# Reordering of the Strassen feed-forward block boundary: weight-quarter loads and quarter spills on the sync queue, hidden-part copies on ScalarE, hidden-part differences and product evacuation on VectorE

A Trainium2 kernel in raw Bass, reviewed for correctness before it was run.

## The reference

~~~python
import jax, jax.numpy as jnp
from jax import lax
import numpy as np
D_MODEL = 1024
BATCH = 1
SEQ = 1024
DEPTH = 2
DEC_BATCH = 8
DEC_SEQ = 4
PAST_LEN = 4096
PAGE_SIZE = 128
N_HEADS = 8
NOPE_DIM = 64
ROPE_DIM = 32
V_DIM = 64
Q_LORA = 256
KV_LORA = 128
MLA_WIDTH = N_HEADS * V_DIM
GM_GROUPS = 8
GM_HEAD_DIM = 64
GM_WIDTH = GM_GROUPS * GM_HEAD_DIM
CHUNK = 128
IN_WIDTH = Q_LORA + KV_LORA + ROPE_DIM + 2 * GM_WIDTH
D_FF = 4 * D_MODEL
ROPE_THETA = 10000.0
EPS = 1e-6
Q_BLOCK = 128
ATTN_SCALE = (NOPE_DIM + ROPE_DIM) ** -0.5
NEG_INF = -1e30
kernel_name = "hybrid_mla_chunk_gmlp_decode_step"
def rmsnorm(x, g):
    xf = x.astype(jnp.float32)
    y = xf * lax.rsqrt(jnp.mean(xf * xf, axis=-1, keepdims=True) + EPS)
    return (y * g.astype(jnp.float32)).astype(x.dtype)
def rope(x, pos):
    half = ROPE_DIM // 2
    freqs = ROPE_THETA ** (-jnp.arange(half, dtype=jnp.float32) / half)
    ang = pos.astype(jnp.float32)[:, None] * freqs[None, :]
    cos = jnp.cos(ang)[None, :, None, :]
    sin = jnp.sin(ang)[None, :, None, :]
    x1 = x[..., :half].astype(jnp.float32)
    x2 = x[..., half:].astype(jnp.float32)
    out = jnp.concatenate([x1 * cos - x2 * sin, x2 * cos + x1 * sin], axis=-1)
    return out.astype(x.dtype)
def project(h, pos, w_in, q_norm, w_uq, kv_norm, w_uk, v_norm):
    z = jnp.einsum('btd,de->bte', h, w_in)
    s1 = Q_LORA
    s2 = s1 + KV_LORA
    s3 = s2 + ROPE_DIM
    s4 = s3 + GM_WIDTH
    q_lat, c_kv, k_pe, u, v = jnp.split(z, [s1, s2, s3, s4], axis=-1)
    q = jnp.einsum('btr,rhe->bthe', rmsnorm(q_lat, q_norm), w_uq)
    q_nope, q_pe = q[..., :NOPE_DIM], q[..., NOPE_DIM:]
    q_pe = rope(q_pe, pos)
    q_abs = jnp.einsum('bthn,chn->bthc', q_nope, w_uk)
    c_kv = rmsnorm(c_kv, kv_norm)
    k_pe = rope(k_pe[:, :, None, :], pos)[:, :, 0, :]
    v = rmsnorm(v, v_norm)
    return q_abs, q_pe, c_kv, k_pe, u, v
def latent_attention(q_abs, q_pe, c_kv, k_pe, q_pos, k_pos, w_uv):
    s = (jnp.einsum('bqhc,bkc->bhqk', q_abs, c_kv, preferred_element_type=jnp.float32)
         + jnp.einsum('bqhr,bkr->bhqk', q_pe, k_pe, preferred_element_type=jnp.float32)) * ATTN_SCALE
    mask = k_pos[None, :] <= q_pos[:, None]
    s = jnp.where(mask[None, None], s, NEG_INF)
    p = jax.nn.softmax(s, axis=-1).astype(c_kv.dtype)
    o_lat = jnp.einsum('bhqk,bkc->bqhc', p, c_kv)
    o = jnp.einsum('bqhc,chv->bqhv', o_lat, w_uv)
    return o.reshape(o.shape[0], o.shape[1], MLA_WIDTH)
def prompt_attention(q_abs, q_pe, c_kv, k_pe, w_uv):
    B, T = q_abs.shape[0], q_abs.shape[1]
    nb = T // Q_BLOCK
    qa = q_abs.reshape(B, nb, Q_BLOCK, N_HEADS, KV_LORA).transpose(1, 0, 2, 3, 4)
    qp = q_pe.reshape(B, nb, Q_BLOCK, N_HEADS, ROPE_DIM).transpose(1, 0, 2, 3, 4)
    k_pos = jnp.arange(T, dtype=jnp.int32)
    def one_block(args):
        qa_b, qp_b, i = args
        q_pos = i * Q_BLOCK + jnp.arange(Q_BLOCK, dtype=jnp.int32)
        return latent_attention(qa_b, qp_b, c_kv, k_pe, q_pos, k_pos, w_uv)
    o = lax.map(one_block, (qa, qp, jnp.arange(nb, dtype=jnp.int32)))
    return o.transpose(1, 0, 2, 3).reshape(B, T, MLA_WIDTH)
def chunk_gating(u, v, w_s, b_s):
    B, T = u.shape[0], u.shape[1]
    n_chunks = -(-T // CHUNK)
    pad = n_chunks * CHUNK - T
    vp = jnp.pad(v, ((0, 0), (0, pad), (0, 0))).reshape(B, n_chunks, CHUNK, GM_GROUPS, GM_HEAD_DIM)
    w = w_s * jnp.tril(jnp.ones((CHUNK, CHUNK), dtype=w_s.dtype))
    mixed = jnp.einsum('gij,bnjgd->bnigd', w, vp) + b_s.T[None, None, :, :, None]
    mixed = mixed.reshape(B, n_chunks * CHUNK, GM_WIDTH)[:, :T]
    return u * mixed
def trunk_layer(x, pos, attend, nm_pre, nm_post, w_in, q_norm, w_uq, kv_norm, w_uk, w_uv,
                v_norm, w_s, b_s, w_out, nf_pre, nf_post, w_up, w_down):
    h = rmsnorm(x, nm_pre)
    q_abs, q_pe, c_kv, k_pe, u, v = project(h, pos, w_in, q_norm, w_uq, kv_norm, w_uk, v_norm)
    a_out = attend(q_abs, q_pe, c_kv, k_pe, w_uv)
    g_out = chunk_gating(u, v, w_s, b_s)
    mix = jnp.einsum('bte,ed->btd', jnp.concatenate([a_out, g_out], axis=-1), w_out)
    x = x + rmsnorm(mix, nm_post)
    hf = jnp.einsum('btd,df->btf', rmsnorm(x, nf_pre), w_up)
    f = jnp.einsum('btf,fd->btd', jnp.square(jax.nn.relu(hf)), w_down)
    x = x + rmsnorm(f, nf_post)
    return x, c_kv, k_pe, v
def setup_inputs(seed: int = 0) -> dict:
    key = jax.random.key(seed)
    ks = jax.random.split(key, 24)
    n_pages = PAST_LEN // PAGE_SIZE
    n_phys = (DEC_BATCH * n_pages * 5) // 4
    f32 = jnp.float32
    def nrm(k, shape, scale=1.0):
        return jax.random.normal(k, shape, f32) * scale
    def gain(k, shape):
        return 1.0 + 0.1 * jax.random.normal(k, shape, f32)
    page_table = jax.random.permutation(ks[4], n_phys)[:DEC_BATCH * n_pages]
    page_table = page_table.reshape(DEC_BATCH, n_pages).astype(jnp.int32)
    return {
        "x_prompt": nrm(ks[0], (BATCH, SEQ, D_MODEL)),
        "x_sample": nrm(ks[1], (DEC_BATCH, DEC_SEQ, D_MODEL)),
        "cache_kv_latent": nrm(ks[2], (DEPTH, n_phys, PAGE_SIZE, KV_LORA)),
        "cache_k_rope": nrm(ks[3], (DEPTH, n_phys, PAGE_SIZE, ROPE_DIM)),
        "page_table": page_table,
        "norm_mix_pre": gain(ks[5], (DEPTH, D_MODEL)),
        "norm_mix_post": gain(ks[6], (DEPTH, D_MODEL)),
        "w_in": nrm(ks[7], (DEPTH, D_MODEL, IN_WIDTH), D_MODEL ** -0.5),
        "q_norm": gain(ks[8], (DEPTH, Q_LORA)),
        "w_uq": nrm(ks[9], (DEPTH, Q_LORA, N_HEADS, NOPE_DIM + ROPE_DIM), Q_LORA ** -0.5),
        "kv_norm": gain(ks[10], (DEPTH, KV_LORA)),
        "w_uk": nrm(ks[11], (DEPTH, KV_LORA, N_HEADS, NOPE_DIM), KV_LORA ** -0.5),
        "w_uv": nrm(ks[12], (DEPTH, KV_LORA, N_HEADS, V_DIM), KV_LORA ** -0.5),
        "v_norm": gain(ks[13], (DEPTH, GM_WIDTH)),
        "w_spatial": nrm(ks[14], (DEPTH, GM_GROUPS, CHUNK, CHUNK), CHUNK ** -0.5),
        "b_spatial": gain(ks[15], (DEPTH, GM_GROUPS, CHUNK)),
        "w_out": nrm(ks[16], (DEPTH, MLA_WIDTH + GM_WIDTH, D_MODEL), (MLA_WIDTH + GM_WIDTH) ** -0.5),
        "norm_ffn_pre": gain(ks[17], (DEPTH, D_MODEL)),
        "norm_ffn_post": gain(ks[18], (DEPTH, D_MODEL)),
        "w_ff_up": nrm(ks[19], (DEPTH, D_MODEL, D_FF), D_MODEL ** -0.5),
        "w_ff_down": nrm(ks[20], (DEPTH, D_FF, D_MODEL), D_FF ** -0.5),
    }
def reference(x_prompt, x_sample, cache_kv_latent, cache_k_rope, page_table,
              norm_mix_pre, norm_mix_post, w_in, q_norm, w_uq, kv_norm, w_uk, w_uv,
              v_norm, w_spatial, b_spatial, w_out, norm_ffn_pre, norm_ffn_post,
              w_ff_up, w_ff_down):
    B, T = x_prompt.shape[0], x_prompt.shape[1]
    DB, DT = x_sample.shape[0], x_sample.shape[1]
    past_len = page_table.shape[1] * PAGE_SIZE
    pos_prompt = jnp.arange(T, dtype=jnp.int32)
    pos_sample = past_len + jnp.arange(DT, dtype=jnp.int32)
    xp, xs = x_prompt, x_sample
    ckv_p, kpe_p, ckv_s, kpe_s, v_s = [], [], [], [], []
    for l in range(DEPTH):
        weights = (norm_mix_pre[l], norm_mix_post[l], w_in[l], q_norm[l], w_uq[l], kv_norm[l],
                   w_uk[l], w_uv[l], v_norm[l], w_spatial[l], b_spatial[l], w_out[l],
                   norm_ffn_pre[l], norm_ffn_post[l], w_ff_up[l], w_ff_down[l])
        xp, c_p, k_p, _ = trunk_layer(xp, pos_prompt, prompt_attention, *weights)
        past_c = cache_kv_latent[l][page_table].reshape(DB, past_len, KV_LORA)
        past_k = cache_k_rope[l][page_table].reshape(DB, past_len, ROPE_DIM)
        k_pos = jnp.arange(past_len + DT, dtype=jnp.int32)
        def sample_attention(q_abs, q_pe, c_kv, k_pe, w_uv_l, past_c=past_c, past_k=past_k, k_pos=k_pos):
            keys_c = jnp.concatenate([past_c, c_kv], axis=1)
            keys_k = jnp.concatenate([past_k, k_pe], axis=1)
            return latent_attention(q_abs, q_pe, keys_c, keys_k, pos_sample, k_pos, w_uv_l)
        xs, c_s, k_s, vrows = trunk_layer(xs, pos_sample, sample_attention, *weights)
        ckv_p.append(c_p.reshape(B, T // PAGE_SIZE, PAGE_SIZE, KV_LORA))
        kpe_p.append(k_p.reshape(B, T // PAGE_SIZE, PAGE_SIZE, ROPE_DIM))
        ckv_s.append(c_s)
        kpe_s.append(k_s)
        v_s.append(vrows)
    new_kv_latent_prompt = jnp.stack(ckv_p, axis=0)
    new_k_rope_prompt = jnp.stack(kpe_p, axis=0)
    new_kv_latent_sample = jnp.stack(ckv_s, axis=0)
    new_k_rope_sample = jnp.stack(kpe_s, axis=0)
    new_chunk_v_sample = jnp.stack(v_s, axis=0)
    return (xp, xs, new_kv_latent_prompt, new_k_rope_prompt, new_kv_latent_sample, new_k_rope_sample, new_chunk_v_sample)
_drawn_inputs = setup_inputs
def setup_inputs(seed=0):
    import zlib
    import numpy as np
    out = dict(_drawn_inputs(seed))
    spreads = {}
    factors = {'cache_k_rope': 4.425, 'q_norm': 5.904}
    for name, (base, spread) in spreads.items():
        noise = np.random.default_rng([zlib.crc32(name.encode()), seed]).standard_normal(out[name].shape)
        drawn = base * np.exp(spread * noise) if base else spread * noise
        out[name] = __import__('jax').numpy.asarray(drawn.astype(out[name].dtype))
    for name, factor in factors.items():
        out[name] = (out[name] * factor).astype(out[name].dtype)
    return out
~~~

## The kernel before

This version passed the check below.

Parts that the change does not touch are left out, as marked.

~~~python
from contextlib import ExitStack
import numpy as np
import concourse.bass as bass
from concourse import mybir
F32 = mybir.dt.float32
F32R = mybir.dt.float32r
I32 = mybir.dt.int32
ALU = mybir.AluOpType
ACT = mybir.ActivationFunctionType
AX = mybir.AxisListType
P = 128
D = 1024
KD = D // P
DEPTH = 2
SEQ = 1024
DB, DT = 8, 4
NS = DB * DT
TOK = SEQ + NS
NG, GW = 3, TOK // 3
NB = SEQ // P
HEADS, NOPE, ROPE, VD = 8, 64, 32, 64
QL, CL = 256, 128
GM = 512
GROUPS = 8
FF = 4096
FB = 8
PAST, PAGE = 4096, 128
PAGES = PAST // PAGE
N_PHYS = DB * PAGES * 5 // 4
SCALE = float((NOPE + ROPE) ** -0.5)
NEG = -1e30
EPS = 1e-6
TW = 1024
NX = KD * NG
Z_Q, Z_C, Z_K, Z_V, Z_U, NZ = 0, 2, 3, 4, 8, 12
UNITS_IN, UNITS_Q, UNITS_OUT, UNITS_UP, UNITS_DOWN = NZ, 8, KD, 4, KD
TILES_Q = 2
T_OUT = NZ + TILES_Q
TILES_LAYER = T_OUT + KD + FB * 8
SB = FB - 1
RB = SB - 1
N_DN, N_BODY, N_END = 6, 12, 9
OPS_STREAM = T_OUT - 2 + KD + 2 + N_DN + 1 + RB * N_BODY + N_END
RAW_TILES = T_OUT - 4 + KD + 4 + 4
UNITS_LAYER = UNITS_IN + UNITS_OUT + UNITS_UP + UNITS_DOWN
HB, HW = TOK // 2, TOK // 4
TURN = (0, 3, 2, 1)
PRODUCTS = [(2, 1, (2, 2), True, (1, 1)), (0, 2, (3, 5), False, (0, 1)), (1, 0, (1, 1), True, (0, 0)),
            (0, 3, (6, 6), False, (0, 1)), (1, 1, (7, 7), False, (1, 1)), (0, 2, (8, 8), False, (1, 0)),
            (1, 0, (9, 9), True, (0, 0))]
PH = 4
HIDS, HIDS_BODY = 9, 7
UPS = [(2, 0, 1, 1, True), (0, 0, 0, 0, True), (1, 1, 1, 0, False), (0, 0, 1, 1, False),
       (1, 1, 0, 1, True), (0, 1, 1, 0, False), (1, 0, 1, 0, False)]
UH = 2 * len(UPS)
T_1, T_2, B_22, T_3, T_4 = range(5)
G_MIX_PRE, G_MIX_POST, G_FFN_PRE, G_FFN_POST, G_Q, G_C, G_V, NGAIN = 0, 8, 16, 24, 32, 34, 35, 39
C_TRIG, C_ID, C_TRI, C_TRIL, C_NEW, C_WD = 0, TOK, TOK + P, TOK + 2 * P, TOK + 3 * P, TOK + 3 * P + 2 * NS
C_ROW = C_WD + NS
C_ALL = C_ROW + 1
QUADS, QB = DB // 4, 4
CHUNKS = PAST // 512
STEPS = QUADS * CHUNKS
CBUFS = 3
PAIRS = HEADS // 2
KQ = NOPE + ROPE
EARLY = 3
JOBS = [(u, j) for u in range(PAIRS) for j in ([0, 7, 1, 6, 2, 5, 3, 4] if u < PAIRS - 1 else [4, 3, 5, 2, 6, 1, 7, 0])]
HALVES = 2 * len(JOBS)
K_AT = {19: (2, 0), 23: (2, 1), 35: (3, 0), 39: (3, 1)}
# ... lines 71 to 95 left out
RING, RING_AT = ring_table()
RING_ACT = sum(row[1] == "act" for row in RING)
RING_DVE = len(RING) - RING_ACT
# ... lines 99 to 126 left out
def build(nc, xT, wst, gains, pre, wuq, wuk, wuv, wsp, bsp, cache_c, cache_k, pages, consts,
          yT, o_cp, o_kp, o_cs, o_ks, o_vs, x_spill):
    with ExitStack() as ctx:
        def sb(name, shape, dt=F32):
            return ctx.enter_context(nc.sbuf_tensor(name, shape, dt))
        def sem(name):
            return ctx.enter_context(nc.semaphore(name))
        with nc.sbuf_tensor("x2", [P, KD, TOK], F32) as x2:
            pass
        with nc.sbuf_tensor("free_a", [P, 4 * TOK], F32) as free_a:
            pass
        hh = sb("hh", [P, KD, TOK], F32R)
        with nc.sbuf_tensor("free_b", [P, 4 * TOK], F32) as free_b:
            pass
        with nc.sbuf_tensor("hl_raw", [P, KD, TOK], F32) as hl_raw:
            pass
        hl = sb("hl", [P, KD, TOK], F32R)
        with nc.sbuf_tensor("x", [P, KD, TOK], F32) as x:
            pass
        with nc.sbuf_tensor("scratch", [P, KD * TOK], F32) as scr:
# ... lines 147 to 149 left out
        with nc.sbuf_tensor("z_low", [P, 10 * TOK], F32) as z_low:
            with nc.sbuf_tensor("zw", [P, 2, TOK], F32R) as zw:
# ... lines 152 to 161 left out
        with nc.sbuf_tensor("cw", [P, 2, TOK], F32R) as cw:
# ... lines 163 to 175 left out
        hq = nc.dram_tensor("h_quarters", (5, 2, P, 4 * HB), F32, kind="Internal").ap()
        tq = nc.dram_tensor("t_quarters", (2, P, 4 * HB), F32, kind="Internal").ap()
# ... lines 178 to 220 left out
        psum = ctx.enter_context(nc.psum_tensor("psum", [P, 8, 512], F32))
        ps = [psum[:, i, :] for i in range(8)]
        S = {}
# ... lines 224 to 239 left out
        SQ_TILES = 1 + 0 + 3 + 5 + 7 + 3 + 7
# ... lines 241 to 321 left out
        h_sq = count("h_sq", 4 * FB)
        h_sum = count("h_sum", 5 + 4 * RB)
        dn_q = count("dn_q", 64 * SB)
        dn_a11 = count("dn_a11", 32 * SB)
        dn_a12 = count("dn_a12", 32 * SB)
        up_q = count("up_q", 64 * SB)
        up_a11 = count("up_a11", 32 * SB)
# ... lines 329 to 339 left out
        hq1_out = count("hq1_out", 80)
        hq3_out = count("hq3_out", 112)
        xa_in = count("xa_in", 32)
        xb_in = count("xb_in", 32)
        xq_new = count("xq_new", 4)
        tr_dve = count("tr_dve", 3)
        tr_pool = count("tr_pool", 1)
        t_hi = count("t_hi", 4)
        t_lo = count("t_lo", 4)
        dn_full = count("dn_full", 28 * SB)
        dn_free = count("dn_free", 28 * SB)
# ... lines 351 to 383 left out
        def up_banks(st, u):
            return psum[:, up_bank(st, u):up_bank(st, u) + 2, 0:HW]
        def part_of(m, kh, nh):
            return m[:, 4 * kh:4 * kh + 4, HB * nh:HB * nh + HB]
        def rinv_of(half, n):
# ... lines 389 to 404 left out
        def _(sp):
# ... lines 406 to 412 left out
            for l in range(DEPTH):
# ... lines 414 to 446 left out
                sp.wait_ge(x_stored.sem, at.value(x_stored))
                sp.wait_ge(hl_new.sem, at.value(hl_new))
                sp.wait_ge(acc_full.sem, at.value(acc_full))
                sp.dma_start(ws, wsp[l]).then_inc(gate_in.sem, 16)
# ... lines 451 to 526 left out
                                 x[:, :, cols(g)]).then_inc(x_stored.sem, 16)
                sp.dma_start(gpre[:, :], pre[l]).then_inc(pre_in.sem, 16)
                base = T_OUT - TILES_Q + KD
                def quarter_in(dst, tile, row, col, done, after=None):
                    src = [wst[l, tile + (2 * row + e)] for e in range(2)]
                    if after is not None:
                        splits(after)
                    for e in range(2):
                        sp.dma_start(dst[:, TW // 2 * e:TW // 2 * e + TW // 2],
                                     src[e][:, TW // 2 * col:TW // 2 * col + TW // 2]).then_inc(done.sem, 16)
                def splits(n):
                    sp.wait_ge(split.sem, at.value(split, n))
                def keep(t, kh, done):
                    for n, m in enumerate((hh, hl)):
                        sp.dma_start(flat(hq[t, n]), part_of(m, kh, 1).bitcast(F32)).then_inc(done.sem, 16)
                    at.step(done, 32)
                sp.wait_ge(root_full.sem, at.whole(root_full, 7))
                down0, up1 = base + 4, base + 8
                quarter_in(a21, down0, 1, 0, dn_q)
                quarter_in(a22, down0, 1, 1, dn_q)
                quarter_in(a11, down0, 0, 0, dn_a11)
                quarter_in(a12, down0, 0, 1, dn_a12)
                splits(0)
                quarter_in(u22, up1, 1, 1, up_q)
                splits(1)
                quarter_in(u21, up1, 1, 0, up_q)
                sp.wait_ge(hl_new.sem, at.whole(hl_new, KD))
                keep(B_22, 1, hq3_out)
                xs = x_spill.rearrange("k p t -> p k t")
                at.step(x_stored, 48)
                sp.wait_ge(x_stored.sem, at.value(x_stored))
                sp.wait_ge(acc_full.sem, at.whole(acc_full, UNITS_IN - 2 + UNITS_OUT + UNITS_UP))
                sp.wait_ge(hq3_out.sem, at.value(hq3_out))
                sp.dma_start(part_of(hl_raw, 0, 1), part_of(xs, 0, 0)).then_inc(xa_in.sem, 16)
                sp.dma_start(part_of(x2, 0, 1), part_of(xs, 0, 1)).then_inc(xa_in.sem, 16)
                sp.dma_start(part_of(hl_raw, 1, 1), part_of(xs, 1, 1)).then_inc(xb_in.sem, 16)
                sp.dma_start(part_of(x2, 1, 1), part_of(xs, 1, 0)).then_inc(xb_in.sem, 16)
                sp.wait_ge(tr_dve.sem, at.value(tr_dve, 2))
                sp.dma_start(flat(tq[0]), part_of(x2, 0, 1)).then_inc(hq1_out.sem, 16)
                at.step(hq1_out, 16)
                splits(4)
                quarter_in(u11, up1, 0, 0, up_a11)
                sp.wait_ge(t_lo.sem, at.value(t_lo, 1))
                keep(T_1, 0, hq1_out)
                splits(6)
                quarter_in(u12, up1, 0, 1, up_a12)
                sp.wait_ge(tr_pool.sem, at.value(tr_pool, 1))
                sp.dma_start(flat(tq[1]), part_of(x2, 1, 1)).then_inc(hq3_out.sem, 16)
                at.step(hq3_out, 16)
                sp.wait_ge(t_lo.sem, at.value(t_lo, 2))
                keep(T_2, 1, hq3_out)
                at.step(split, N_DN + 1)
                def weights_of(tile, again, first):
                    quarter_in(a22, tile + 4, 1, 1, dn_q, 0)
                    quarter_in(a21, tile + 4, 1, 0, dn_q)
                    quarter_in(a11, tile + 4, 0, 0, dn_a11, 2)
                    quarter_in(a12, tile + 4, 0, 1, dn_a12, 3)
                    if first:
                        sp.wait_ge(t_lo.sem, at.value(t_lo, 3))
                        keep(T_3, 1, hq3_out)
                    quarter_in(u22, tile + 8, 1, 1, up_q, 5)
                    if first:
                        sp.wait_ge(t_lo.sem, at.value(t_lo, 4))
                        keep(T_4, 0, hq1_out)
                    quarter_in(u21, again, 1, 0, up_q, 6)
                    quarter_in(u11, tile + 8, 0, 0, up_a11, 9)
                    quarter_in(u12, tile + 8, 0, 1, up_a12, 11)
                    at.step(split, N_BODY)
                weights_of(up1, up1 + 8, True)
                with sp.Fori(0, RB - 1) as i:
                    at.enter(i, {split: N_BODY})
                    weights_of(i * 8 + (base + 16), (i + 1) * 8 + (base + 16), False)
                    at.leave(RB - 1)
                for t in range(4):
# ... lines 601 to 609 left out
                if l < DEPTH - 1:
                    sp.wait_ge(hid_l.sem, at.whole(hid_l, hid_l.per))
                    for u in range(2):
                        sp.dma_start(nxt[u], wst[l + 1, u]).then_inc(nxt_in.sem, 16)
                sp.dma_start(x2[:, :, :], x_spill.rearrange("k p t -> p k t")).then_inc(x_loaded.sem, 16)
                at.step(x_new, NX)
                at.done()
# ... lines 617 to 640 left out
        def _(pool):
# ... lines 642 to 646 left out
            for l in range(DEPTH):
# ... lines 648 to 705 left out
                def block_parts():
                    low_one(1, u21)
                    sum_3(u21, u22)
                    sum_1(a21, a22, dn_q, up_full, 2)
                    low_elsewhere()
                    low_elsewhere()
                    sum_2(a21, a11, dn_a11)
                    low_one(0, u21)
                    sum_4(s4, a12, a21, dn_a12)
                    low_elsewhere()
                    at.step(up_full, UH)
                    low_one(0, s4)
                    low_one(1, a11)
                    sum_1(u21, u22, up_q, dn_full, PH)
                    low_one(0, a21)
                    sum_3(a21, a22)
                    low_one(1, a21)
                    low_one(0, a22)
                    next_ups()
                    low_one(1, a12)
                    at.step(dn_full, 28)
                    last_sum()
# ... lines 728 to 779 left out
                taken_elsewhere()
                sum_1(a21, a22, dn_q)
                sum_2(a21, a11, dn_a11)
                pool.wait_ge(split.sem, at.value(split, -1))
                sum_4(s4, a12, a21, dn_a12, False)
                split_one(0, s4)
                split_one(1, a11)
                sum_1(u21, u22, up_q, dn_full, PH)
                low_one(0, a21)
                sum_3(a21, a22)
                low_one(1, a21)
                low_one(0, a22)
                low_one(1, a12)
                at.step(dn_full, 28)
                pool.wait_ge(tr_dve.sem, at.value(tr_dve, 3))
                pool.wait_ge(xq_new.sem, at.value(xq_new, 4))
                pool.tensor_tensor(part_of(x2, 1, 1), part_of(x2, 1, 1), part_of(hl_raw, 1, 1),
                                   ALU.subtract).then_inc(tr_pool.sem, 1)
                next_ups()
                last_sum()
                block_parts()
                with pool.Fori(0, RB - 1) as i:
                    at.enter(i, {split: N_BODY, wfree: N_BODY, dn_hi: N_BODY, dn_full: 28, up_full: UH, dn_q: 64, dn_a11: 32,
                                 dn_a12: 32, up_q: 64, up_a11: 32, up_a12: 32})
                    block_parts()
                    at.leave(RB - 1)
# ... lines 806 to 819 left out
        def _(act):
# ... lines 821 to 863 left out
            def next_h(gain):
# ... lines 865 to 869 left out
                high_h(range(EARLY, KD), gain)
            def f_squares(two):
                at.step(fsq_free)
                act.wait_ge(fsq_free.sem, at.value(fsq_free, -2))
                act.activation(f_slot[at.k.get(fsq_full, 0) % 2], two, ACT.Square).then_inc(fsq_full.sem, 1)
                at.step(fsq_full)
            def high_w(s, raw_value, free_value):
# ... lines 877 to 898 left out
            for l in range(DEPTH):
# ... lines 900 to 904 left out
                for first, n in ((Z_Q, 2), (Z_C, 1), (Z_V, 4)):
# ... lines 906 to 908 left out
                    if first == Z_Q:
                        act.wait_ge(x_stored.sem, at.value(x_stored))
                        act.wait_ge(hl_new.sem, at.value(hl_new))
                    if first == Z_C:
                        act.wait_ge(qz_new.sem, at.value(qz_new, 1))
# ... lines 914 to 1091 left out
                next_h(gn[:, G_FFN_PRE:G_FFN_PRE + KD])
                act.wait_ge(hl_new.sem, at.whole(hl_new, KD))
                at.step(x_stored, 48)
                act.wait_ge(x_stored.sem, at.value(x_stored))
# ... lines 1096 to 1099 left out
                def high_hid(t, ks, src):
                    act.activation(hid_of(t, hidh)[:, ks, :], src[:, ks, :], ACT.Copy).then_inc(hid_h.sem, 1)
                    at.step(hid_h)
                def high_sum(t, ks, done, src):
                    at.step(h_sum)
                    act.wait_ge(h_sum.sem, at.value(h_sum))
                    if done:
                        act.wait_ge(dn_full.sem, at.value(dn_full, done))
# ... lines 1108 to 1111 left out
                def hidden_parts(ups):
                    at.step(wfree, ups)
                    both, one, two = slice(0, 2), slice(0, 1), slice(1, 2)
                    squared(0)
                    squared(1)
                    act.drain()
                    high_hid(0, both, b11)
                    high_sum(1, both, 0, b12)
                    squared(2)
                    act.drain()
                    high_hid(2, one, b22)
                    squared(3)
                    act.drain()
                    high_hid(2, two, b22)
                    high_sum(3, one, 0, b12)
                    high_sum(3, two, 0, b12)
                    gained(hl_raw, 0, 1, 0, xa_in)
                    gained(x2, 0, 1, 0, xa_in)
                    high_sum(1, both, PH, b11)
                    at.step(s2_new)
                    act.wait_ge(s2_new.sem, at.value(s2_new))
                    high_down(0, 3, a21)
                    gained(hl_raw, 1, 1, 1, xb_in)
                    high_sum(2, both, 2 * PH, b12)
                    gained(x2, 1, 1, 1, xb_in)
                    at.step(s3_new)
                    act.wait_ge(s3_new.sem, at.value(s3_new))
                    high_down(1, 4, a21)
                    act.wait_ge(dn_full.sem, at.value(dn_full, 3 * PH))
                    high_hid(0, both, b21)
                    high_down(0, 5, a22)
                    high_t(0, 1, hq1_out, 16)
                    high_down(1, 6, a12)
                    at.step(up_a11, 32)
                    act.wait_ge(up_a11.sem, at.value(up_a11))
                    high_down(0, 7, u11)
                    at.step(dn_full, 28)
                    at.step(dn_a11, 32)
                    at.step(wfree, N_DN + 1)
                    high_t(1, 0, hq3_out, 48)
                def gained(src, kh, nh, gains_at, loaded):
                    act.wait_ge(loaded.sem, at.whole(loaded, 32))
                    for k in range(4):
# ... lines 1155 to 1158 left out
                def high_t(kh, n, stored, so_far):
                    if stored is not None:
                        act.wait_ge(stored.sem, at.whole(stored, so_far))
                    act.activation(part_of(hh, kh, 1), part_of(hl_raw, kh, 1), ACT.Copy).then_inc(t_hi.sem, 1)
                def load(t, kh, done, free):
                    act.wait_ge(up_full.sem, at.value(up_full, free))
                    for n, m in enumerate((hh, hl)):
                        act.dma_start(part_of(m, kh, 1).bitcast(F32), flat(hq[t, n])).then_inc(done.sem, 16)
                    at.step(done, 32)
                def load_raw(t, kh, done, free):
                    act.wait_ge(up_full.sem, at.value(up_full, free))
                    act.dma_start(part_of(hl_raw, kh, 1), flat(tq[t])).then_inc(done.sem, 16)
                    at.step(done, 16)
                def copies(f, st, row, half):
# ... lines 1173 to 1175 left out
                def new_sum(s):
                    at.step(s)
                    act.wait_ge(s.sem, at.value(s))
                def weight(n, src):
                    high_down(n % 2, n, src)
                def square_of(part):
# ... lines 1182 to 1184 left out
                def first_half(first, stored=True):
                    new_sum(s2_new)
                    weight(1, u21)
                    copies(0, 1, 1, 1)
                    if first:
                        act.wait_ge(hq1_out.sem, at.whole(hq1_out, 48))
                    load(B_22, 0, hq1_in, 2)
                    copies(1, 0, 0, 0)
                    new_sum(s4_new)
                    weight(2, us4)
                    copies(2, 0, 0, 1)
                    if first:
                        act.wait_ge(hq3_out.sem, at.whole(hq3_out, 80))
                        load_raw(0, 1, hq3_in, 6)
                    else:
                        load(T_3, 1, hq3_in, 6)
                    at.step(up_a12, 32)
                    act.wait_ge(up_a12.sem, at.value(up_a12))
                    weight(3, u12)
                    if first:
                        load_raw(1, 0, hq1_in, 8)
# ... lines 1206 to 1209 left out
                    new_sum(s3_new)
                    weight(4, u21)
                    square_of(b12)
                def both_halves(first):
                    both = slice(0, 2)
                    first_half(first)
                    if first:
                        act.wait_ge(hq1_in.sem, at.value(hq1_in))
                        high_t(0, 3, None, 0)
                    weight(5, u22)
                    square_of(b11)
                    high_sum(1, both, 0, b12)
                    if first:
                        act.wait_ge(hq3_out.sem, at.whole(hq3_out, 112))
                    load(T_2, 1, hq3_in, 12)
                    new_sum(s4_new)
                    weight(6, s4)
                    square_of(b22)
                    act.drain()
                    high_hid(2, both, b22)
                    high_hid(0, both, b11)
                    if first:
                        act.wait_ge(hq1_out.sem, at.whole(hq1_out, 80))
                    load(T_1, 0, hq1_in, 14)
                    at.step(dn_a11, 32)
                    act.wait_ge(dn_a11.sem, at.value(dn_a11))
                    weight(7, a11)
                    square_of(b21)
                    high_sum(3, both, 0, b12)
                    high_sum(1, both, PH, b11)
                    new_sum(s2_new)
                    weight(8, a21)
                    high_sum(2, both, 2 * PH, b12)
                    new_sum(s3_new)
                    weight(9, a21)
                    act.wait_ge(dn_full.sem, at.value(dn_full, 3 * PH))
                    high_hid(0, both, b21)
                    weight(10, a22)
                    weight(11, a12)
                    at.step(up_a11, 32)
                    act.wait_ge(up_a11.sem, at.value(up_a11))
                    weight(12, u11)
                    at.step(up_full, UH)
                    at.step(dn_full, 28)
                    at.step(wfree, N_BODY)
                at.step(wfree, T_OUT - 2 + KD)
                hidden_parts(2)
                both_halves(True)
                with act.Fori(0, RB - 1) as i:
                    at.enter(i, {act_new: 4, hid_h: HIDS_BODY, h_sum: 4, dn_full: 28, up_full: UH, s2_new: 2, s3_new: 2, s4_new: 2,
                                 wfree: N_BODY, up_a11: 32, up_a12: 32, dn_a11: 32, hq1_in: 96, hq3_in: 64})
                    both_halves(False)
                    at.leave(RB - 1)
                def last_hid(row, half, part):
                    act.drain()
                    act.activation(hidh[:, 2 * row:2 * row + 2, HB * half:HB * half + HB], part, ACT.Copy).then_inc(hid_h.sem, 1)
                    at.step(hid_h)
                first_half(False)
                last_hid(0, 1, b12)
                weight(5, u22)
                for row, half, part in ((0, 0, b11), (1, 1, b22), (1, 0, b21)):
                    square_of(part)
                    last_hid(row, half, part)
# ... lines 1273 to 1320 left out
        def _(dve):
# ... lines 1322 to 1348 left out
            for k in range(KD):
                dve.wait_ge(hh_new.sem, k + 1)
                dve.scalar_tensor_tensor(out=hl[:, k, :], in0=x[:, k, :], scalar=gpre[:, k:k + 1],
                                         in1=hh[:, k, :].bitcast(F32), op0=ALU.mult,
                                         op1=ALU.subtract).then_inc(hl_new.sem, 1)
            dve.wait_ge(s_first, 144)
            for l in range(DEPTH):
# ... lines 1356 to 1378 left out
                def after_f(g, pairs, done=True):
                    for _ in range(pairs):
                        two = f_slot[at.k.get(fsq_full, 0) % 2]
                        at.step(fsq_full)
                        dve.wait_ge(fsq_full.sem, at.value(fsq_full))
                        for u in range(2):
                            dve.drain()
                            ins = dve.tensor_tensor(sacc[:, cols(g)], sacc[:, cols(g)], two[:, u, :], ALU.add)
                        ins.then_inc(fsq_free.sem, 1)
                    if done:
                        finish_sums()
                def low_h(ks, gain):
                    for k in ks:
                        at.step(hh_new)
                        dve.wait_ge(hh_new.sem, at.value(hh_new))
                        dve.scalar_tensor_tensor(out=hl[:, k, :], in0=x[:, k, :], scalar=gain[:, k:k + 1],
                                                 in1=hh[:, k, :].bitcast(F32), op0=ALU.mult,
                                                 op1=ALU.subtract).then_inc(hl_new.sem, 1)
                        at.step(hl_new)
                def by_root(g, h):
                    if h == 0:
# ... lines 1400 to 1413 left out
                if l:
                    at.k[hh_new] = at.k[hl_new] = EARLY - KD
                at.step(small_in, 16)
                dve.wait_ge(small_in.sem, at.value(small_in))
# ... lines 1418 to 1700 left out
                def parts_of(first, second=False):
                    def ups_of():
# ... lines 1703 to 1709 left out
                        for u in range(2):
                            added(4, 1, 0, 0, u)
                        relu_of(b11, 0)
                        if second:
                            low_t(0)
# ... lines 1715 to 1717 left out
                        squares_done(2)
                        less(b12, b12, b11, both).then_inc(h_sum.sem, 1)
                        added(5, 0, 1, 1, 1)
                        relu_of(b22, 1)
# ... lines 1722 to 1736 left out
                    def squares_done(n):
                        at.step(h_sq, n)
                        dve.wait_ge(h_sq.sem, at.value(h_sq))
                    def less(out, a, b, ks):
                        return dve.tensor_tensor(out[:, ks, :], a[:, ks, :], b[:, ks, :], ALU.subtract)
                    def low(t, ks, src):
                        at.step(hid_h)
                        dve.wait_ge(hid_h.sem, at.value(hid_h))
                        dve.tensor_tensor(hid_of(t, hidl)[:, ks, :], src[:, ks, :], hid_of(t, hidh)[:, ks, :].bitcast(F32),
                                          ALU.subtract).then_inc(hid_l.sem, 1)
                    def take(f, units):
                        i, half = PRODUCTS[f][4]
                        for u in units:
                            at.step(dn_full)
                            dve.wait_ge(dn_full.sem, at.value(dn_full))
                            part = quarter(4 * i + u, half)
                            if first and (i, half) not in [product[4] for product in PRODUCTS[:f]]:
                                ins = dve.tensor_copy(part, dn_banks(u))
                            else:
                                ins = dve.tensor_tensor(part, dn_banks(u), part, ALU.add)
                            ins.then_inc(dn_free.sem, 1)
                    both, one, two = slice(0, 2), slice(0, 1), slice(1, 2)
                    if not first:
                        ups_of()
                        less(b12, b22, b12, both).then_inc(h_sum.sem, 1)
                        take(0, TURN)
                        low(0, both, b11)
                        dve.drain()
                        low(3, both, b12)
                        take(1, TURN)
                        less(b11, b12, b11, both).then_inc(h_sum.sem, 1)
                        squares_done(1)
                        less(b12, b21, b12, both).then_inc(h_sum.sem, 1)
                        take(2, TURN)
                        low(1, both, b11)
                        take(3, TURN)
                        low(2, both, b12)
                        take(4, TURN)
                        low(0, both, b21)
                        take(5, TURN)
                        take(6, TURN)
                        dve.drain()
                        return
                    relu(0)
                    relu(1)
                    low_h(range(EARLY, KD), gn[:, G_FFN_PRE:G_FFN_PRE + KD])
                    low_w(1, at.whole(w_hi, 5))
                    dve.drain()
                    squares_done(2)
                    less(b12, b12, b11, both).then_inc(h_sum.sem, 1)
                    low(0, both, b11)
                    low(1, both, b12)
                    relu(2)
                    low(2, one, b22)
                    relu(3)
                    squares_done(1)
                    less(b12, b22, b12, one).then_inc(h_sum.sem, 1)
                    take(0, TURN[:2])
                    low(2, two, b22)
                    take(0, TURN[2:])
                    low(3, one, b12)
                    take(1, TURN[:2])
                    less(b11, b12, b11, one)
                    dve.drain()
                    less(b12, b21, b12, one)
                    squares_done(1)
                    less(b12, b22, b12, two).then_inc(h_sum.sem, 1)
                    low(3, two, b12)
                    dve.drain()
                    less(b11, b12, b11, two).then_inc(h_sum.sem, 1)
                    take(1, TURN[2:])
                    low(1, both, b11)
                    less(b12, b21, b12, two).then_inc(h_sum.sem, 1)
                    take(2, TURN)
                    raw_t(2, part_of(hl_raw, 0, 1), part_of(x2, 0, 1), part_of(hl_raw, 0, 1))
                    low(2, both, b12)
                    take(3, TURN[:2])
                    raw_t(3, part_of(x2, 0, 1), part_of(hl_raw, 1, 1), part_of(x2, 0, 1))
                    take(3, TURN[2:])
                    raw_t(3, part_of(hl_raw, 1, 1), part_of(hl_raw, 1, 1), part_of(hl_raw, 0, 1))
                    low(0, both, b21)
                    take(4, TURN)
                    take(5, TURN[:2])
                    low_t(0)
                    take(5, TURN[2:])
                    take(6, TURN)
                    dve.drain()
                    low_t(1)
                    at.step(dn_hi, 5)
                def low_weight(n, src):
                    dve.wait_ge(dn_hi.sem, at.value(dn_hi, n))
                    dve.tensor_tensor(wl[:, n % 2, :], src, wh[:, n % 2, :].bitcast(F32),
                                      ALU.subtract).then_inc(split.sem, 1)
                def raw_t(n, out, left, right):
                    dve.wait_ge(xq_new.sem, at.whole(xq_new, n))
                    dve.drain()
                    dve.tensor_tensor(out, left, right, ALU.subtract).then_inc(tr_dve.sem, 1)
                def low_t(kh):
                    at.step(t_hi)
                    dve.wait_ge(t_hi.sem, at.value(t_hi))
                    dve.tensor_tensor(part_of(hl, kh, 1), part_of(hl_raw, kh, 1), part_of(hh, kh, 1).bitcast(F32),
                                      ALU.subtract).then_inc(t_lo.sem, 1)
                def added(f, st, row, half, u):
                    dve.wait_ge(up_full.sem, at.value(up_full, 2 * f + u + 1))
# ... lines 1841 to 1856 left out
                def block_of():
# ... lines 1858 to 1868 left out
                    for u in range(2):
                        added(4, 1, 0, 0, u)
                    relu_of(b11, 0)
                    low_weight(5, u22)
                    at.step(dn_hi, 5)
# ... lines 1874 to 1876 left out
                    relu_of(b22, 1)
                    low(0, 0, b11)
                    last_relu(0)
                    last_relu(1)
                    at.step(up_full, UH)
                    at.step(up_act, 6)
                    low(1, 1, b22)
                    low(1, 0, b21)
                    for m in range(4):
                        if m == 2 and l < DEPTH - 1:
# ... lines 1887 to 1925 left out
                dve.wait_ge(x_loaded.sem, at.value(x_loaded))
                new_x(0, 0, x2)
                take_down(1, 1)
                after_f(1, 2)
                take_down(0, 2)
                new_x(0, 1, x2)
                after_f(2, 1, l == DEPTH - 1)
                take_down(1, 2)
                if l == DEPTH - 1:
                    by_root(1, 0).then_inc(s_scaled, 1)
                    new_x(1, 1, x2)
                    by_root(2, 0).then_inc(s_scaled, 1)
                    new_x(2, 1, x2)
                    dve.tensor_tensor(x[:, 2:4, cols(2)], z[:, 2:4, cols(2)], x2[:, 2:4, cols(2)],
                                      ALU.add).then_inc(x_new.sem, 2)
                else:
                    new_x(1, 0, x2)
                    after_f(2, 1)
                    new_x(1, 1, x2)
                    for h in range(2):
                        new_x(2, h, x2)
                    sums(KD)
                    low_w(0, at.whole(w_hi, 7))
# ... lines 1949 to 1951 left out
        def _(pe):
# ... lines 1953 to 1972 left out
            for l in range(DEPTH):
# ... lines 1974 to 2057 left out
                def in_ready(k):
                    pe.wait_ge(hl_new.sem, at.value(hl_new, k + 1 - KD))
                def hl_ready(k):
                    at.step(hl_new)
                    pe.wait_ge(hl_new.sem, at.value(hl_new))
                for u in range(2, UNITS_IN):
                    take_tile()
# ... lines 2065 to 2449 left out
                def downs(early=False):
                    for f, (s, t, ready, fresh, _) in enumerate(PRODUCTS):
# ... lines 2452 to 2462 left out
                        for u in TURN:
                            if f:
                                pe.wait_ge(dn_free.sem, at.value(dn_free, 1 - PH))
                            elif early and u in (0, 2):
                                pe.wait_ge(acc_free.sem, at.value(acc_free, u // 2 - 1))
                            elif not early and u < 2:
                                pe.wait_ge(up_dve.sem, at.value(up_dve, u - 1))
                            at.step(dn_free)
                            waits = u == TURN[0] and ready[1] > ready[0]
                            if u == TURN[0]:
                                pe.wait_ge(hid_l.sem, at.value(hid_l, ready[0]))
# ... lines 2474 to 2594 left out
def _constants():
    pos = np.concatenate([np.arange(SEQ), np.tile(PAST + np.arange(DT), DB)]).astype(np.float32)
# ... lines 2597 to 2616 left out
def kernel(**inputs):
# ... lines 2618 to 2627 left out
    def tiles(m, n):
        L, K, N = m.shape
# ... lines 2630 to 2656 left out
    ins = [nc.dram_tensor(k, v.shape, mybir.dt.from_np(v.dtype), kind="ExternalInput").ap() for k, v in arrays.items()]
    shapes = {"yT": (KD, P, TOK), "o_cp": (DEPTH, NB, P, CL), "o_kp": (DEPTH, NB, P, ROPE), "o_cs": (DEPTH, NS, CL),
              "o_ks": (DEPTH, NS, ROPE), "o_vs": (DEPTH, NS, GM)}
    outs = [nc.dram_tensor(k, s, F32, kind="ExternalOutput").ap() for k, s in shapes.items()]
    spill = nc.dram_tensor("x_spill", (KD, P, TOK), F32, kind="Internal").ap()
# ... lines 2662 to 2669 left out
~~~

## The change

The change shortens waits in the blocked feed-forward part, where seven quarter products replace eight. The sync queue loads `a11` and `a12` first, spills B_22 earlier, and moves the T_2 spill behind the next block's first weight loads. ScalarE prepares the next down weight before it copies hidden sums. VectorE forms the sums `b11` and `b12` earlier and interleaves `take` with `low`, so that TensorE is refilled sooner and one pipeline drain leaves the loop body.

~~~diff
--- before.py
+++ after.py
@@ -541,18 +541,18 @@
                         sp.dma_start(flat(hq[t, n]), part_of(m, kh, 1).bitcast(F32)).then_inc(done.sem, 16)
                     at.step(done, 32)
                 sp.wait_ge(root_full.sem, at.whole(root_full, 7))
                 down0, up1 = base + 4, base + 8
+                quarter_in(a11, down0, 0, 0, dn_a11)
+                quarter_in(a12, down0, 0, 1, dn_a12)
                 quarter_in(a21, down0, 1, 0, dn_q)
                 quarter_in(a22, down0, 1, 1, dn_q)
-                quarter_in(a11, down0, 0, 0, dn_a11)
-                quarter_in(a12, down0, 0, 1, dn_a12)
+                sp.wait_ge(hl_new.sem, at.whole(hl_new, KD))
+                keep(B_22, 1, hq3_out)
                 splits(0)
                 quarter_in(u22, up1, 1, 1, up_q)
                 splits(1)
                 quarter_in(u21, up1, 1, 0, up_q)
-                sp.wait_ge(hl_new.sem, at.whole(hl_new, KD))
-                keep(B_22, 1, hq3_out)
                 xs = x_spill.rearrange("k p t -> p k t")
                 at.step(x_stored, 48)
                 sp.wait_ge(x_stored.sem, at.value(x_stored))
                 sp.wait_ge(acc_full.sem, at.whole(acc_full, UNITS_IN - 2 + UNITS_OUT + UNITS_UP))
@@ -572,14 +572,15 @@
                 quarter_in(u12, up1, 0, 1, up_a12)
                 sp.wait_ge(tr_pool.sem, at.value(tr_pool, 1))
                 sp.dma_start(flat(tq[1]), part_of(x2, 1, 1)).then_inc(hq3_out.sem, 16)
                 at.step(hq3_out, 16)
-                sp.wait_ge(t_lo.sem, at.value(t_lo, 2))
-                keep(T_2, 1, hq3_out)
                 at.step(split, N_DN + 1)
                 def weights_of(tile, again, first):
                     quarter_in(a22, tile + 4, 1, 1, dn_q, 0)
                     quarter_in(a21, tile + 4, 1, 0, dn_q)
+                    if first:
+                        sp.wait_ge(t_lo.sem, at.value(t_lo, 2))
+                        keep(T_2, 1, hq3_out)
                     quarter_in(a11, tile + 4, 0, 0, dn_a11, 2)
                     quarter_in(a12, tile + 4, 0, 1, dn_a12, 3)
                     if first:
                         sp.wait_ge(t_lo.sem, at.value(t_lo, 3))
@@ -1126,15 +1127,15 @@
                     high_sum(3, one, 0, b12)
                     high_sum(3, two, 0, b12)
                     gained(hl_raw, 0, 1, 0, xa_in)
                     gained(x2, 0, 1, 0, xa_in)
-                    high_sum(1, both, PH, b11)
                     at.step(s2_new)
                     act.wait_ge(s2_new.sem, at.value(s2_new))
                     high_down(0, 3, a21)
+                    high_sum(1, both, PH, b11)
                     gained(hl_raw, 1, 1, 1, xb_in)
+                    gained(x2, 1, 1, 1, xb_in)
                     high_sum(2, both, 2 * PH, b12)
-                    gained(x2, 1, 1, 1, xb_in)
                     at.step(s3_new)
                     act.wait_ge(s3_new.sem, at.value(s3_new))
                     high_down(1, 4, a21)
                     act.wait_ge(dn_full.sem, at.value(dn_full, 3 * PH))
@@ -1235,17 +1236,17 @@
                     act.wait_ge(dn_a11.sem, at.value(dn_a11))
                     weight(7, a11)
                     square_of(b21)
                     high_sum(3, both, 0, b12)
-                    high_sum(1, both, PH, b11)
                     new_sum(s2_new)
                     weight(8, a21)
-                    high_sum(2, both, 2 * PH, b12)
+                    high_sum(1, both, PH, b11)
                     new_sum(s3_new)
                     weight(9, a21)
+                    high_sum(2, both, 2 * PH, b12)
+                    weight(10, a22)
                     act.wait_ge(dn_full.sem, at.value(dn_full, 3 * PH))
                     high_hid(0, both, b21)
-                    weight(10, a22)
                     weight(11, a12)
                     at.step(up_a11, 32)
                     act.wait_ge(up_a11.sem, at.value(up_a11))
                     weight(12, u11)
@@ -1758,14 +1759,15 @@
                     both, one, two = slice(0, 2), slice(0, 1), slice(1, 2)
                     if not first:
                         ups_of()
                         less(b12, b22, b12, both).then_inc(h_sum.sem, 1)
-                        take(0, TURN)
+                        take(0, TURN[:2])
                         low(0, both, b11)
-                        dve.drain()
+                        take(0, TURN[2:])
+                        less(b11, b12, b11, both).then_inc(h_sum.sem, 1)
+                        take(1, TURN[:2])
                         low(3, both, b12)
-                        take(1, TURN)
-                        less(b11, b12, b11, both).then_inc(h_sum.sem, 1)
+                        take(1, TURN[2:])
                         squares_done(1)
                         less(b12, b21, b12, both).then_inc(h_sum.sem, 1)
                         take(2, TURN)
                         low(1, both, b11)
@@ -1804,22 +1806,21 @@
                     low(3, two, b12)
                     dve.drain()
                     less(b11, b12, b11, two).then_inc(h_sum.sem, 1)
                     take(1, TURN[2:])
+                    less(b12, b21, b12, two).then_inc(h_sum.sem, 1)
+                    raw_t(2, part_of(hl_raw, 0, 1), part_of(x2, 0, 1), part_of(hl_raw, 0, 1))
                     low(1, both, b11)
-                    less(b12, b21, b12, two).then_inc(h_sum.sem, 1)
-                    take(2, TURN)
-                    raw_t(2, part_of(hl_raw, 0, 1), part_of(x2, 0, 1), part_of(hl_raw, 0, 1))
+                    take(2, TURN[:2])
+                    raw_t(3, part_of(x2, 0, 1), part_of(hl_raw, 1, 1), part_of(x2, 0, 1))
+                    take(2, TURN[2:])
+                    raw_t(3, part_of(hl_raw, 1, 1), part_of(hl_raw, 1, 1), part_of(hl_raw, 0, 1))
                     low(2, both, b12)
-                    take(3, TURN[:2])
-                    raw_t(3, part_of(x2, 0, 1), part_of(hl_raw, 1, 1), part_of(x2, 0, 1))
-                    take(3, TURN[2:])
-                    raw_t(3, part_of(hl_raw, 1, 1), part_of(hl_raw, 1, 1), part_of(hl_raw, 0, 1))
+                    take(3, TURN)
                     low(0, both, b21)
                     take(4, TURN)
-                    take(5, TURN[:2])
                     low_t(0)
-                    take(5, TURN[2:])
+                    take(5, TURN)
                     take(6, TURN)
                     dve.drain()
                     low_t(1)
                     at.step(dn_hi, 5)
~~~

## The check

The check is the build for the chip, then a run in the instruction-level simulator with its race detector on. The run must end, and the outputs must be finite and agree with the reference within bounds. The ways it can end:

A. it passes
B. a data race: two accesses to the same memory (SBUF, PSUM or DRAM) that nothing orders, a PSUM bank conflict among them
C. a semaphore race: a wait that different increments can meet, or an increment or clear that is not ordered with a wait and can change what the wait sees
D. deadlock or hang: instructions wait on each other for ever, whether the build finds the cycle, the simulator stops, or the run times out
E. NaN or inf turns up in an output or on the way
F. wrong values: finite, but they differ from the reference by more than the check allows
G. a read of memory that was never written or still holds another tile's data, or an access out of bounds
H. the build refuses the kernel: no space, an operand or instruction that the hardware rules do not allow, or a check of the builder such as low-precision accumulation
I. the chip stops the program with an error

## The review, before the run

**VectorE, loop body (`if not first`): least trusted.**
`less(b12, b22, b12, both)` writes `b12`. The new order is then `take(0, TURN[:2])`, `low(0, both, b11)`, `take(0, TURN[2:])`, `less(b11, b12, b11, both)`. That last instruction reads the `b12` VectorE has just written.

Before, more than one thing stood between them. One was `dve.drain()`. Another was `low(3, both, b12)`, whose `hid_h` wait is met by `high_sum(3, both, 0, b12)`, which itself waited for the `h_sum` increment of the `b12` write. The drain is now deleted and `low(3)` comes after the read.

The remaining waits do not close the gap:
- `low(0)` waits for `hid_h` 3 of the block, from `high_hid(0, both, b11)`. ScalarE issues that before it waits for the second `h_sum`.
- `take(0, ...)` waits for `dn_full` of product 0. That product needs the low part of slot 1 and `up_dve`, both supplied before the `b12` write. Only `if f:` products wait on `dn_free`, so `take(0)` cannot chain back either.

The five intervening instructions synchronise nothing. The Trainium skill's VectorE page says the per-instruction flush does not make a same-engine read-after-write safe. It also says one intervening op removed the staleness on silicon, so values are probably right, but a detector working from semaphores and drains sees an unordered pair. The code itself drains before dependent VectorE work elsewhere (`after_f`, `raw_t`).

**Same-engine write-after-read.**
`low(0)` reads `b11` before `less(b11, ...)` writes it. The old body already had `less(b11, b12, b11)` followed by `less(b12, b21, b12)` with only an unrelated square wait between, and it passed. This pattern, in which the later instruction itself reads the view it overwrites, was accepted there.

**First block, VectorE.**
`less(b12, b21, b12, two)` moves ahead of `low(1)`. Its input `b12` was settled by `low(3, two, b12)` and the drain after it. `raw_t` keeps its own drain, so the third call's read of `hl_raw(0,1)` is ordered. `low_t(0)` needs `t_hi` 1. `high_t(0, 1, hq1_out, 16)` follows weight 5, which needs nothing of product 5, so putting it before `take(5)` makes no cycle.

**Counts.**
- Body `hid_h`: ScalarE order is slots 1, 2, 0, 3, 1, 2, 0. The visible `low` order after `ups_of` is still 0, 3, 1, 2, 0.
- First block: the last three remain 1, 2, 0, as numbers 7, 8, 9.
- `h_sum` order is unchanged: the `b11` sum, then the `b12` sum.
- `xq_new` still counts `hl_raw` 0, `x2` 0, `hl_raw` 1, `x2` 1, so the waits for 2, 3 and 4 hold.
- `hq3_out` is still 32 + 16 + 32 + 32. T_2 cannot satisfy the wait for 48, since its own `t_lo` 2 follows that wait.

**Hidden slots reused.**
`high_sum(1, ..., PH, ...)`, `high_sum(2, ..., 2 * PH, ...)` and the `3 * PH` wait still guard the second use of `hidh` slots 1, 2 and 0 in a block. The matching `low` inherits the order through `hid_h`.

**Deadlock.**
- Weight 8 waits for product 1, which needs `take(0)`; the slot 1 sum that follows it carries no wait.
- Weight 9 waits for product 2, which needs `take(1)`. `low(3)` inside it needs `high_sum(3)`, issued before weight 8.
- Weight 10 needs product 3, not the final `high_hid`.
- One hidden point is product 1's `hid_l` threshold in the loop. If it included `low(3)`, `take(1, TURN[:2])` would hang. Product 1 uses slot 2, so that is unlikely.

**Sync queue.**
The four `a` quarters were already issued without waits between them, so their permutation is safe. The B_22 spill waits for `hl_new`, which does not need `u21` or `u22`. T_2 now follows `splits(0)`. That needs weight 7, which ScalarE issues before its `hq3_out` wait for 80. `load_raw(0, 1, hq3_in, 6)` still waits for 80 before it overwrites T_2's memory, since `hl_raw` and `hl` share it.

**Shapes, dtypes, numerics.**
No instruction's operands change and no arithmetic is reassociated.

Chances: A 29%, B 60%, C 2%, D 5%, E 0.5%, F 2%, G 0.5%, H 0.5%, I 0.5%.
Forecast: B

## The result

The version failed with a data race.

~~~text
RaceCondition: Single-core race (core 0)
READ(z) without proper synchronization with prior op WRITE(z) which is DVE instruction #654, but this READ is only synchronized with DVE instructions through #652.
Prior Instruction I-9677 : DVE TensorTensor out=[dt.float32@z_set+8976:[[12672, 128], [1056, 2], [1, 528]]] in=[dt.float32@z_set+11088:[[12672, 128], [1056, 2], [1, 528]], dt.float32@z_set+8976:[[12672, 128], [1056, 2], [1, 528]]] op=AluOpType.subtract  update:S[h_sum]++1
Current Instruction I-9688 : DVE TensorTensor out=[dt.float32@z_set+8448:[[12672, 128], [1056, 2], [1, 528]]] in=[dt.float32@z_set+8976:[[12672, 128], [1056, 2], [1, 528]], dt.float32@z_set+8448:[[12672, 128], [1056, 2], [1, 528]]] op=AluOpType.subtract  update:S[h_sum]++1
~~~

## The repair

A later version passed the same check. Against the failing version:

~~~diff
--- before.py
+++ after.py
@@ -1757,18 +1757,19 @@
                                 ins = dve.tensor_tensor(part, dn_banks(u), part, ALU.add)
                             ins.then_inc(dn_free.sem, 1)
                     both, one, two = slice(0, 2), slice(0, 1), slice(1, 2)
                     if not first:
                         ups_of()
                         less(b12, b22, b12, both).then_inc(h_sum.sem, 1)
                         take(0, TURN[:2])
                         low(0, both, b11)
                         take(0, TURN[2:])
+                        dve.drain()
                         less(b11, b12, b11, both).then_inc(h_sum.sem, 1)
                         take(1, TURN[:2])
                         low(3, both, b12)
                         take(1, TURN[2:])
                         squares_done(1)
                         less(b12, b21, b12, both).then_inc(h_sum.sem, 1)
                         take(2, TURN)
                         low(1, both, b11)
                         take(3, TURN)
~~~

## Why

The fault is in the VectorE body for blocks after the first (`if not first`). Two instructions there touch the same quarter of `z`:

- `less(b12, b22, b12, both).then_inc(h_sum.sem, 1)` writes `b12`.
- `less(b11, b12, b11, both).then_inc(h_sum.sem, 1)` reads `b12`.

The addresses in the message identify them. `TOK` is 1056 and `HB` is 528.

- 8448 is 8 × 1056, the start of `b11`.
- 8976 adds 528, which is `b12`.
- 11088 is 10 × 1056 + 528, which is `b22`.

I-9677 writes 8976 from 11088 and 8976, so it is the first `less`. I-9688 writes 8448 from 8976 and 8448, so it is the second.

The instruction names also fit the new order. Between the two lie `take(0, TURN[:2])` (two waits, two operations), `low(0, both, b11)` (one wait, one operation) and `take(0, TURN[2:])` (two and two). That is ten instructions, and 9677 + 10 + 1 = 9688, if the names are consecutive.

None of the five waits reaches back to the first `less`.

- The four `dn_full` waits in `take(0, ...)` need product 0 on TensorE. With `early` false, the printed waits that apply to it are on `hid_l` before its first unit and on `up_dve` before units 0 and 1; the `dn_free` wait stands under `if f:`.
- The `hid_h` wait in `low(0)` is met by `high_hid(0, both, b11)`. ScalarE issues that before `high_sum(3, both, 0, b12)`, the instruction that waits for the `h_sum` increment of this `b12` write.

So VectorE has learned only of its own instructions up to some earlier point. The message says "only synchronized with DVE instructions through #652", while the write is #654. Program order on one engine did not count as ordering for this read after a write.

In the passing version, `dve.drain()` and `low(3, both, b12)` stood between the two. The drain waits for the engine to go idle. `low(3)` waits for a `hid_h` that ScalarE raises only after it has seen the `h_sum` of the `b12` write. The change deleted the first and moved the second behind the read, along with `take(1, TURN)`, so these orderings went at once. Either one alone should have been enough by this reasoning. The repaired version, where `low(3)` still follows the read, shows it for the drain; no run shows it for `low(3)` alone.

The repair is one line: `dve.drain()` after `take(0, TURN[2:])` and before `less(b11, b12, b11, both)`. VectorE then finishes the `b12` write before the read starts. It cures the missing order rather than hiding it, since it adds a real dependency at the point of use. It keeps the new interleaving of `take`, `low` and `less`.

All other parts of the change are kept in the repaired version, which passed. That covers the sync queue's permuted quarter loads, the moved B_22 and T_2 spills, ScalarE's reordered weights and sums, and the first block's reordered `raw_t`, `low` and `take` calls. They have nothing to do with this fault.

The evidence does not settle which wait or drain, one of the five waits or something earlier, supplies the figure 652, because parts of `ups_of` and of the TensorE code are left out. The message comes from the block before the loop, which runs this branch before any loop trip does.

## On a chip

Wrong values are unlikely. The skill's VectorE page (VectorE: DVE Perf Modes) measured stale same-engine reads between consecutive operations with no semaphore, and found that one intervening VectorE operation removed them; the printed code puts five between this write and this read. Those measurements covered other instructions and are no guarantee, and nothing shown ran this version on a chip.

## The review in hindsight

The review was right in letter, line and mechanism. The deciding step was to ask what still ordered the `b12` write before the read once the drain was gone. It found two former orderings, "One was `dve.drain()`" and the `hid_h` wait of `low(3)`, and followed each of the remaining waits to its source. Noticing that `low(0)` waits on an increment ScalarE makes before it sees the second `h_sum` closed the last way out.

One link was stated more firmly than the printed code allows. It says that the slot 1 low part and `up_dve` are "both supplied before the `b12` write". The low part can be counted: product 0 asks for one low part of the block, and only five of the block's seven stand after `ups_of`. The `up_dve` increments are in lines that are left out. The message, with its bound of #652, agrees with it.

## What to carry to other kernels

When a drain is deleted or an operation carrying a semaphore wait is moved, list at least each write before it and each read after it on the same engine, and find what orders every pair now. Intervening operations that neither drain nor wait did not order this read after the write for the race detector; check for each wait whether its increment comes from the completion of the write in question or from something ordered after it. One wait in an unrelated-looking operation may be carrying a dependency for a later instruction, as `low(3, both, b12)` did here.
